# A change to a kernel

A Trainium2 kernel in raw Bass. Each change is traced through the code before it is run; then its result is given, and at the end why.

## The inputs

From the reference program:

~~~python
D_MODEL = 1024
BATCH = 1
SEQ = 256
DEPTH = 2
D_MIX = D_MODEL
N_DIRS = 2
DN_HEADS = 4
DN_DK = 128
DN_DV = 128
DN_KEY = DN_HEADS * DN_DK
DN_VAL = DN_HEADS * DN_DV
DN_CONV = 5
DN_CHUNK = 64
HY_WIDTH = D_MIX - DN_VAL
HY_ORDER = 2
HY_SHORT = 3
HY_EMB = 33
HY_FILTER_HIDDEN = 64
HY_DIRS = 2
HY_FAST_DECAY_PCT = 0.3
HY_SLOW_DECAY_PCT = 1.5
HY_DECAY_TARGET = 1e-2
D_FF = 2816
RMS_EPS = 1e-6
_O_Q = DN_KEY
_O_K = 2 * DN_KEY
_O_V = _O_K + DN_VAL
_O_Z = _O_V + DN_VAL
_O_B = _O_Z + N_DIRS * DN_HEADS
_O_A = _O_B + N_DIRS * DN_HEADS
D_IN = _O_A + 3 * HY_WIDTH
IN_SPLITS = (_O_Q, _O_K, _O_V, _O_Z, _O_B, _O_A)
DA_HEADS = 4
DA_QK_DIM = 64
DA_V_DIM = 2 * DA_QK_DIM
RET_HEADS = 4
RET_QK_DIM = 64
RET_V_DIM = 64
RET_CHUNK = 128
SC_WIDTH = 256
SC_GROUPS = 4
CONV_W = 3
REL_BUCKETS = 32
REL_MAX_DIST = 128
ROPE_THETA = 10000.0
Q_BLOCK = 128
EPS = 1e-6
N_BRANCH = 3
DA_QK_W = DA_HEADS * 2 * DA_QK_DIM
DA_V_W = DA_HEADS * DA_V_DIM
RET_QK_W = RET_HEADS * RET_QK_DIM
def setup_inputs(seed=0):
    out = dict(first_inputs(seed))
    for name, value in second_inputs(seed + 1).items():
        if name != "x":
            out[name + "_2"] = value
    return out
def setup_inputs(seed=0):
    import zlib
    import numpy as np
    out = dict(_drawn_inputs(seed))
    spreads = {}
    factors = {'dn_norm': 3.93,
     'hy_f_freq': 8.0,
     'hy_norm': 2.749,
     'ffn2_norm': 4.392,
     'b_gate_2': 8.0,
     'da_q_norm_g_2': 4.211,
     'da_k_norm_g_2': 4.69,
     'da_subln_g_2': 4.041,
     'ret_norm_g_2': 5.753,
     'sc_conv_b_2': 6.973,
     'ffn_conv_b_2': 7.08}
    for name, (base, spread) in spreads.items():
        noise = np.random.default_rng([zlib.crc32(name.encode()), seed]).standard_normal(out[name].shape)
        drawn = base * np.exp(spread * noise) if base else spread * noise
        out[name] = __import__('jax').numpy.asarray(drawn.astype(out[name].dtype))
    for name, factor in factors.items():
        out[name] = (out[name] * factor).astype(out[name].dtype)
    return out
~~~

## The kernel

This version passes the check below. Parts that the changes do not touch are left out, as marked.

~~~python
import math
from contextlib import ExitStack
import numpy as np
import concourse.bass as bass
import concourse.mybir as mybir
F32 = mybir.dt.float32
F32R = mybir.dt.float32r
I32 = mybir.dt.int32
F16 = mybir.dt.float16
ALU = mybir.AluOpType
ACT = mybir.ActivationFunctionType
AX_X = mybir.AxisListType.X
P = 128
D = 1024
L = 256
RB = L // P
KC = D // P
DEPTH = 2
FF = 2816
NF = FF // P
EPS = 1e-6
KB = 1024
HEADS, DIRS, DN = 4, 2, 512
HYW, EMB, HID = 512, 33, 64
CONV1, CONV_HY = 5, 3
D_IN = 4 * DN + 2 * DIRS * HEADS + 3 * HYW
COL_BA = 4 * DN
COL_HY = COL_BA + 2 * DIRS * HEADS
LEVELS = 7
DA_W, RET_W, SC_W = 512, 256, 256
IN2 = 3 * DA_W + 4 * RET_W + 3 * SC_W + 3 * D
BUCKETS, MAX_DIST = 32, 128
HK = 384
MASKED = -1e30
RAW, SLOTS = 3, 4
HALF = 1024
AHEAD = 3
def kinds1():
    ffn = ["A"] * (2 * NF) + ["B"] * NF
    return ffn + ["A"] * 28 + ["B"] * 8 + ffn
def kinds2():
    return ["A"] * 50 + ["B"] * 16 + ["A"] * (2 * NF) + ["B"] * NF
# ... lines 43 to 45 left out
def constants():
# ... lines 47 to 64 left out
            a = (i // s % 2 == 0) & (j // s == i // s + 1)
            lev.append(a if d == 0 else a.T)
    c["masks"] = np.concatenate([neg, np.stack(lev, 1)], 1).astype(np.float16)
    t, f = np.arange(L, dtype=f8)[:, None], np.arange(L, dtype=f8)[None, :]
    th = 2 * math.pi / (2 * L)
    nyq = np.where(f == 0, np.cos(math.pi * t), 0)
    def six(tt, sign, nq):
        co, si = np.cos(th * tt * f), -sign * np.sin(th * tt * f)
        si[:, 0] = 0
        con = co.copy()
        con[:, 0] = nq
        sin_n = si.copy()
        sin_n[:, 0] = nq
        return [co[:, :P], co[:, P:], si[:, :P], si[:, P:], con[:, :P], sin_n[:, :P]]
    fwd = np.stack(six(t, 1, np.cos(math.pi * t[:, 0])), 1)
    bwd = np.stack(six(t + 1, -1, np.cos(math.pi * (t[:, 0] + 1))), 1)
    bwd[L - 1] = 0
    inv_re = np.cos(th * f.T * t.T) * np.where(f.T == 0, 1, 2) / (2 * L)
    inv_im = -np.sin(th * f.T * t.T) * 2 / (2 * L)
    inv_im[0] = np.cos(math.pi * t[:, 0]) / (2 * L)
    inv = np.concatenate([inv_re, inv_im], 0)
    lay = lambda a: a.reshape(a.shape[0] // P, P, -1).transpose(1, 0, 2)
    c["dft"] = np.concatenate([lay(fwd).reshape(P, -1), lay(bwd[:, :5]).reshape(P, -1),
                               lay(inv).reshape(P, -1)], 1).astype(np.float32)
    tt = np.linspace(0.0, 1.0, L)[:, None]
    bands = (EMB - 1) // 2
    ang = (2 * math.pi / L) * t * np.linspace(1e-4, bands - 1, bands)[None]
    c["feats"] = np.concatenate([tt, np.cos(ang), -np.sin(ang)], 1).T.astype(np.float32).copy()
    deltas = np.abs(np.linspace(math.log(1e-2) / 1.5, math.log(1e-2) / 0.3, HYW))
    c["decay"] = lay(np.exp(-tt * deltas)).astype(np.float32)
    inv_f = 10000.0 ** (-np.arange(32, dtype=f8) / 32)
    an = inv_f[np.arange(P) % 32][:, None] * np.arange(L)[None]
    co, si = np.cos(an), np.sin(an)
    c["rotary"] = np.stack([co, si, co / 8, si / 8], 1).astype(np.float32)
    lg = np.log(1.0 - 2.0 ** (-5.0 - np.arange(4)))
    dm = np.zeros((P, 4, 3 * P))
    for h in range(4):
        dg = np.where(j >= i, np.exp(lg[h] * np.maximum(j - i, 0)), 0)
        dm[:, h] = np.concatenate([dg, np.exp(lg[h] * (P + j - i)), dg], 1)
    c["retdecay"] = dm.astype(np.float32)
    n = np.arange(L)
    half = BUCKETS // 2
    large = half + (np.log(np.maximum(n, 1) / half) / math.log(MAX_DIST / half) * (BUCKETS - half)).astype(int)
    bucket = np.where(n < half, n, np.minimum(large, BUCKETS - 1))
    oh = np.zeros((BUCKETS, HK))
# ... lines 110 to 115 left out
    def __init__(self, sem, per, start=0):
        self.sem, self.per, self.start = sem, per, start
    def due(self, l, k):
        return l * self.per + (self.start + k)
class Chain:
    def __init__(self, sem, start, per):
        self.sem, self.start, self.per, self.n = sem, start, per, 0
    def step(self, l):
        self.n += 1
        return l * self.per + (self.start + self.n)
def emit(nc, ins, out, count):
    steps = {}
    with ExitStack() as ctx:
        def sem(name):
            return ctx.enter_context(nc.semaphore(name))
        def sb(name, shape, dt=F32):
            return ctx.enter_context(nc.sbuf_tensor(name, shape, dt))
        def psum(name, shape):
            return ctx.enter_context(nc.psum_tensor(name, shape, F32))
# ... lines 135 to 145 left out
        cols = sb("cols", [P, P])
# ... lines 147 to 160 left out
        ARENA = 107 * KB
        slab = sb("slab", [P, ARENA // 4])
        at0 = nc.sbuf_base - ARENA
        def at(name, kb, shape, dt=F32):
            n = 4 * int(np.prod(shape[1:]))
            assert kb * KB + n <= ARENA, name
            return nc.alloc_sbuf_tensor_at(name, shape, dt, offset=at0 + int(kb * KB))
        hT_hi = at("hT_hi", 0, [P, NF, L], F32R)
        hT_lo = at("hT_lo", 22, [P, NF, L], F32R)
        sg = at("sg", 44, [P, 2, L])
        hfull = at("hfull", 46, [P, 2, L])
        xn = at("xn", 87, [P, RB, D])
        gconv = at("gconv", 48, [P, 2, L])
        spec = at("spec", 0, [P, 2, 5, HYW])
        filt = at("filt", 20, [P, RB, 4, HYW])
        qkvT = at("qkvT", 20, [P, 12, L])
        zT = at("zT", 32, [P, 4, L])
        hyT = at("hyT", 36, [P, 12, L])
        Ysp = at("Ysp", 36, [P, 4, HYW])
        ytmp = at("ytmp", 44, [P, 2, HYW])
        dft = at("dft", 48, [P, 3840])
        dft_f = dft[:, 0:1536].rearrange("p (r b f) -> p r b f", r=RB, b=6)
        dft_b = dft[:, 1536:2816].rearrange("p (r b f) -> p r b f", r=RB, b=5)
        dft_i = dft[:, 2816:3840].rearrange("p (b t) -> p b t", b=4)
        wfilt = at("wfilt", 63, [HID, 4 * HYW])
        decay = at("decay", 71, [P, RB, HYW])
        hynat = at("hynat", 63, [P, RB, 3, HYW])
        featsT = at("featsT", 99.0, [EMB, L])
        fw = at("fw", 100.0, [HID, 4, HID])
        hdn = at("hdn", 101.0, [HID, L])
        farg = at("farg", 102.0, [HID, 2, L])
        skip = at("skip", 83, [P, 2, HYW])
        zz = at("zz", 103, [P, RB, HYW])
        knat = at("knat", 75, [P, RB, HEADS, P])
        vnat = at("vnat", 79, [P, RB, HEADS, P])
        sq = at("sq", 87, [P, 8, L])
        rr = at("rr", 95, [P, 8, L])
        attnT = at("attnT", 83, [P, 4, 4, P])
        DT = at("DT", 91, [P, 4, 4, P])
        MT = at("MT", 0, [P, 4, 4, P])
        T = at("T", 8, [P, 4, 4, P])
        U = at("U", 36, [P, 4, 4, P])
        Pp = at("Pp", 63, [P, 4, 4, P])
        Mm = at("Mm", 99, [P, 4, 4, P])
        qdecT = at("qdecT", 44, [P, 2, 4, P])
# ... lines 206 to 239 left out
        psA = psum("psA", [P, 4, 512])
        psB = psum("psB", [P, 4, 512])
        def pair(name, per1, per2, start=0, between=0):
            h = sem(name)
            return (Signal(h, per1, start), Signal(h, per2, start + DEPTH * per1 + between))
# ... lines 245 to 260 left out
        out_stored = sem("out_stored")
        n_ss = pair("norm_squares", 6, 4, between=2)
        n_xn = pair("norm_scaled", 12, 8, start=1, between=4)
        n_tp = pair("norm_turned", 12, 8)
        n_hi = pair("norm_hi", 12, 8)
        n_lo = pair("norm_lo", 12, 8)
        f_conv = pair("ffn_conv", 0, NF)
        f_act = pair("ffn_silu", 2 * NF, NF)
        f_prod = pair("ffn_product", 2 * NF, NF)
        f_hi = pair("ffn_hi", 2 * NF, NF)
        f_lo = pair("ffn_lo", 2 * NF, NF)
        def one_stack(per):
            return {k: Signal(sem(k), n) for k, n in per.items()}
        NPAR1, NPAR2 = 20, 14
        s1 = one_stack(dict(
            cols_tp=1, cols=1, wba=1, mlp_mm=3, mlp_arg=3, mlp_sin=3, filt_mm=8, filt=8, spec_mm=10, spec=10,
            conv=24, qkv_silu=12, z_silu=4, ba_mm=1, hy_turned=6, hy_nat=6,
            z_mm=8, y_spec=4, inv_mm=4, zz=4, hy_ss=2, hy_zn=1, hy_back=2, y_hi=5, y_lo=5,
            qk_sq=1, qk_mm=1, qk_root=1, qk_norm=1, kv_turned=4, kv_nat=4,
            g_arg=1, g_exp=1, g_sum=1, g_ln=1, g_ready=1, g_cum=1, g_col=1, g_decays=1, g_neg=1,
            row_mm=4, row_arg=4, row_exp=4, q_exp=2, q_dec=2, kk_mm=1, attn=4, mt=4,
            masked=28, p_mm=28, p_copy=24, tp_mm=24, t_new=24, u_tp=20, u_act=20, u_dve=8,
            v1_mm=2, v1=2, k_dec=2, s_mm=2, s_copy=2, ks_mm=2, rest=2, v2_mm=2, v2=2, o_mm=2,
            o_sq=1, o_ss=1, o_root=1, o_y=1))
        s2 = one_stack(dict(
            cols2_tp=1, cols2=1, lam_sum=1, lam_exp=1, lam=1, ev_act=38, ev_dve=9, rg_sig=2, sc_y=1,
            a_sq=1, a_mm=1, a_root=1, a_qk=1, rot_mm=1, rot=1, sc_mm=8, sc_max=8, sc_exp=8, sc_a=4,
            a_turned=4, a_copy=4, oa_mm=2, oa_sq=1, oa_ss=1, oa_root=1, oa_y=1,
            rs_mm=4, rs_dec=4, or_mm=1, or_sq=1, or_ss=1, or_root=1, or_y=1,
            o_hi=3, o_lo=3, br=24, yb_hi=8, yb_lo=8))
        def chain(name):
            h = sem(name)
            n1, n2, mid = count.get(name, (1, 1, 0))
            return (Chain(h, 0, n1), Chain(h, DEPTH * n1 + mid, n2), Chain(h, DEPTH * n1, 0))
        act_chain, dve_chain = chain("act_chain"), chain("dve_chain")
        def raw_half(s, kind):
            u = raw[:, (s // 2) % RAW, :]
            if kind == "A":
                return u.rearrange("p (c n) -> p c n", c=KC)[:, :, (s % 2) * P:(s % 2 + 1) * P]
            return u[:, (s % 2) * HALF:(s % 2 + 1) * HALF]
        def split_half(t, s, kind):
            v = t[:, s % SLOTS, :]
            return v.rearrange("p (c n) -> p c n", c=KC) if kind == "A" else v
        def product(o, a_hi, a_lo, b_hi, b_lo, start, stop, skip=False):
            nc.tensor.matmul(o, a_lo, b_hi, start=start, stop=False, skip_group_check=skip)
            nc.tensor.matmul(o, a_hi, b_lo, start=False, stop=False, skip_group_check=skip)
            return nc.tensor.matmul(o, a_hi, b_hi, start=False, stop=stop, skip_group_check=skip)
        def layer(ap, l):
            v = ap[bass.ds(l, 1)]
            return v.rearrange("o a -> (o a)") if len(ap.shape) == 2 else v.rearrange("o a b -> (o a) b")
        scratch = nc.dram_tensor("bias_rows", (4, HK), F32, kind="Internal").ap()
        block = ctx.enter_context(nc.Block())
        @block.sync
        def _(sp):
            def unit(l, st, u, src):
                sp.wait_ge(lo_done[st].sem, lo_done[st].due(l, 2 * u + 2 - 2 * RAW))
                dst = raw[:, u % RAW, :].rearrange("p (c n) -> p c n", c=src.shape[1])
                sp.dma_start(dst, src).then_inc(raw_loaded[u % RAW][st].sem, 16)
            def columns(w, l, c0):
                return w[bass.ds(l, 1), :, c0:c0 + 2 * P].rearrange("o (c p) n -> p (o c) n", p=P)
            def two_rows(w, l, r0):
                return w[bass.ds(l, 1), r0:r0 + 2 * P, :].rearrange("o (c p) n -> p (o c) n", p=P)
            def param(dst, src):
                sp.dma_start(dst, src).then_inc(param_loaded, 16)
            def load_gain(st, l, q, w):
                sp.wait_ge(n_xn[st].sem, n_xn[st].due(l, 4 * q))
                sp.dma_start(gain[:, :], layer(w, l).partition_broadcast(P)).then_inc(gain_loaded[st].sem, 16)
            def ffn_units(st, l, u0, wg, wu, wd, up0=0, next_gain=None):
                for j in range(NF // 2):
                    unit(l, st, u0 + 2 * j, columns(wg, l, 2 * P * j))
                    unit(l, st, u0 + 2 * j + 1, columns(wu, l, up0 + 2 * P * j))
                    if st == 0 and u0 == 0 and j == 0:
                        layer_params1(l)
                    if next_gain is not None and j == 4:
                        load_gain(st, l, 1, next_gain)
                for j in range(NF // 2):
                    unit(l, st, u0 + NF + j, two_rows(wd, l, 2 * P * j))
# ... lines 338 to 412 left out
        def _(act):
            A = nc.scalar.activation
            def round_half(st, l, n):
                kinds = (KIND1, KIND2)[st]
                if n >= len(kinds):
                    return
                if n % 2 == 0:
                    arrived = raw_loaded[n // 2 % RAW][st]
                    act.wait_ge(arrived.sem, arrived.due(l, 16 * (n // 2 // RAW + 1)))
                act.wait_ge(half_used[st].sem, half_used[st].due(l, n + 1 - SLOTS))
                A(split_half(w_hi, n, kinds[n]), raw_half(n, kinds[n]), ACT.Copy).then_inc(hi_done[st].sem, 1)
            def root(l, ch, dst, src, scale, bias):
                A(dst, src, ACT.Ln, scale=scale, bias=bias).then_inc(ch.sem, 1)
                act.wait_ge(ch.sem, ch.step(l))
                return A(dst, dst, ACT.Exp, scale=-0.5)
            def norm_stats(st, l, x0):
                for rb in range(RB):
                    act.wait_ge(x_ready[st].sem, x_ready[st].due(l, x0 + 2 * (rb + 1)))
                    A(xn[:, rb, :], x[:, rb, :], ACT.Square, accum_out=ss[:, rb:rb + 1]).then_inc(n_ss[st].sem, 1)
            def norm_out(st, l, q):
                for i in range(4):
                    act.wait_ge(n_tp[st].sem, n_tp[st].due(l, 4 * q + i + 1))
                    A(xT_hi[:, 2 * i:2 * i + 2, :], psA[:, i, :].rearrange("p (c n) -> p c n", c=2),
                      ACT.Copy).then_inc(n_hi[st].sem, 1)
# ... lines 437 to 443 left out
                            A(sg[:, i, :], psA[:, i, 0:L], ACT.Silu).then_inc(f_act[st].sem, 1)
                        else:
                            act.wait_ge(f_conv[st].sem, f_conv[st].due(l, NF * f + n + 1))
                            A(sg[:, i, :], gconv[:, i, :], ACT.Silu).then_inc(f_act[st].sem, 1)
                    for i in range(2):
                        n = 2 * j + i
                        round_half(st, l, s0 + 4 * j + 2 + i + AHEAD)
                        act.wait_ge(f_prod[st].sem, f_prod[st].due(l, NF * f + n + 1))
                        A(hT_hi[:, n, :], hfull[:, i, :], ACT.Copy).then_inc(f_hi[st].sem, 1)
                    if st == 0 and f == 0 and j in (2, 4, 6):
                        mlp_sin(l, j // 2 - 1)
                for k in range(NF):
                    round_half(st, l, s0 + 2 * NF + k + AHEAD)
            def mlp_sin(l, k):
                act.wait_ge(s1["mlp_arg"].sem, s1["mlp_arg"].due(l, k + 1))
                A(hdn[:, :], farg[:, 0, :], ACT.Sin).then_inc(s1["mlp_sin"].sem, 1)
            def stack1_mixer(l):
                ch = act_chain[0]
                g = lambda a, b: small[:, a:b]
                for k in range(10):
                    act.wait_ge(s1["spec_mm"].sem, s1["spec_mm"].due(l, k + 1))
                    A(spec[:, k // 5, k % 5, :], psA[:, k % 4, :], ACT.Copy).then_inc(s1["spec"].sem, 1)
                norm_out(0, l, 1)
                for i in range(28):
                    round_half(0, l, 66 + i + AHEAD)
                    if i < 12:
                        act.wait_ge(s1["conv"].sem, s1["conv"].due(l, i + 1))
                        A(qkvT[:, i, :], qkvT[:, i, :], ACT.Silu).then_inc(s1["qkv_silu"].sem, 1)
                    if i >= 24:
                        act.wait_ge(half_used[0].sem, half_used[0].due(l, 66 + i + 1))
                        A(zT[:, i - 24, :], psA[:, i % 4, 0:L], ACT.Silu).then_inc(s1["z_silu"].sem, 1)
# ... lines 475 to 480 left out
                for b in range(4):
                    if b % 2 == 0:
                        act.wait_ge(s1["hy_back"].sem, s1["hy_back"].due(l, b // 2 + 1))
                    A(xT_hi[:, 4 + b, :], psA[:, b // 2, (b % 2) * L:(b % 2 + 1) * L], ACT.Copy,
                      scale=cols[:, 109 + b:110 + b]).then_inc(s1["y_hi"].sem, 1)
                act.wait_ge(s1["qkv_silu"].sem, s1["qkv_silu"].due(l, 12))
                A(sq[:, :, :], qkvT[:, 0:8, :], ACT.Square).then_inc(s1["qk_sq"].sem, 1)
# ... lines 488 to 533 left out
            def stack2_mixer(l):
# ... lines 535 to 539 left out
                for i in range(50):
# ... lines 541 to 555 left out
                    elif i >= 26:
                        act.wait_ge(half_used[1].sem, half_used[1].due(l, i + 1))
                        A(gates[:, i - 26, :], ps, ACT.Sigmoid, bias=cols[:, 12 + i - 26:13 + i - 26]).then_inc(done, 1)
                act.wait_ge(s2["ev_act"].sem, s2["ev_act"].due(l, 38))
                A(sq2[:, :, :], qkT[:, :, :], ACT.Square).then_inc(s2["a_sq"].sem, 1)
# ... lines 561 to 620 left out
        def _(pool):
            pool.sem_inc(lo_done[0].sem, 2 * RAW)
            pool.dma_start(masks[:, :, :], ins["c_masks"]).then_inc(tables_loaded, 16)
            pool.dma_start(dft[:, :], ins["c_dft"]).then_inc(tables_loaded, 16)
            pool.wait_ge(bias_row, 1)
            pool.dma_start(scratch, brow[:, :]).then_inc(bias_stored, 16)
# ... lines 627 to 636 left out
        def _(dve):
            V = nc.vector
            def inverse_root(l, ch, dst, total, scale):
                as_int = dst.bitcast(I32)
                V.tensor_scalar(nv, total, scale, EPS, ALU.mult, ALU.add).then_inc(ch.sem, 1)
                dve.wait_ge(ch.sem, ch.step(l))
                V.tensor_scalar(as_int, nv.bitcast(I32), 1, None, ALU.logical_shift_right).then_inc(ch.sem, 1)
# ... lines 644 to 647 left out
                for k in range(3):
# ... lines 649 to 651 left out
                    dve.wait_ge(ch.sem, ch.step(l))
                    V.scalar_tensor_tensor(dst, ny, 1.5, dst, ALU.add, ALU.mult).then_inc(ch.sem, 1)
                    dve.wait_ge(ch.sem, ch.step(l))
            def norm_scale(st, l, q):
                dve.wait_ge(n_ss[st].sem, n_ss[st].due(l, 2 * q + 2))
                inverse_root(l, dve_chain[st], rstd, ss, 1.0 / D)
                dve.wait_ge(gain_loaded[st].sem, gain_loaded[st].due(l, 16 * (q + 1)))
                for c in range(2):
                    v = slice(c * 512, (c + 1) * 512)
                    for rb in range(RB):
                        V.scalar_tensor_tensor(xn[:, rb, v], x[:, rb, v], rstd[:, rb:rb + 1], gain[:, v],
                                               ALU.mult, ALU.mult).then_inc(n_xn[st].sem, 1)
            def norm_rest(st, l, q):
                for i in range(4):
                    dve.wait_ge(n_hi[st].sem, n_hi[st].due(l, 4 * q + i + 1))
                    v = xT_hi[:, 2 * i:2 * i + 2, :].bitcast(F32)
                    V.tensor_tensor(xT_lo[:, 2 * i:2 * i + 2, :], psA[:, i, :].rearrange("p (c n) -> p c n", c=2), v,
                                    ALU.subtract).then_inc(n_lo[st].sem, 1)
            def add_to_x(st, l, s, scale):
                dve.wait_ge(half_used[st].sem, half_used[st].due(l, s + 1))
                for rb in range(RB):
                    for c in range(2):
                        v = x[:, rb, c * 512:(c + 1) * 512]
                        V.scalar_tensor_tensor(v, psB[:, 2 * rb + c, :], scale, v, ALU.mult, ALU.add)\
                            .then_inc(x_ready[st].sem, 1)
            def ffn(st, l, f, s0):
                ch = dve_chain[st]
                def convolve(n, i):
                    dve.wait_ge(half_used[st].sem, half_used[st].due(l, s0 + 4 * (n // 2) + i + 1))
                    ps, o = psA[:, i, 0:L], gconv[:, i, :]
                    c = lambda k: cols[:, 36 + k * NF + n:37 + k * NF + n]
                    V.tensor_scalar(o, ps, c(2), cols[:, 102 + n:103 + n], ALU.mult, ALU.add).then_inc(ch.sem, 1)
                    dve.wait_ge(ch.sem, ch.step(l))
                    V.scalar_tensor_tensor(o[:, 1:L], ps[:, 0:L - 1], c(1), o[:, 1:L], ALU.mult, ALU.add).then_inc(ch.sem, 1)
                    dve.wait_ge(ch.sem, ch.step(l))
                    V.scalar_tensor_tensor(o[:, 2:L], ps[:, 0:L - 2], c(0), o[:, 2:L], ALU.mult, ALU.add)\
                        .then_inc(f_conv[st].sem, 1)
# ... lines 689 to 695 left out
                        dve.wait_ge(f_act[st].sem, f_act[st].due(l, NF * f + n + 1))
                        if n >= 2:
                            dve.wait_ge(f_lo[st].sem, f_lo[st].due(l, NF * f + n - 1))
                        V.tensor_tensor(hfull[:, i, :], sg[:, i, :], psA[:, 2 + i, 0:L], ALU.mult).then_inc(f_prod[st].sem, 1)
                    for i in range(2):
                        n = 2 * j + i
                        dve.wait_ge(f_hi[st].sem, f_hi[st].due(l, NF * f + n + 1))
                        V.tensor_tensor(hT_lo[:, n, :], hfull[:, i, :], hT_hi[:, n, :].bitcast(F32), ALU.subtract)\
                            .then_inc(f_lo[st].sem, 1)
                    if st == 0 and f == 0:
                        if j == 0:
                            columns_of_rows(l)
                        if j in (2, 4, 6):
                            mlp_argument(l, j // 2 - 1)
            def columns_of_rows(l):
                dve.wait_ge(s1["cols_tp"].sem, s1["cols_tp"].due(l, 1))
                V.tensor_copy(cols[:, 0:117], psB[:, 2, 0:117]).then_inc(s1["cols"].sem, 1)
            def mlp_argument(l, k):
                ch = dve_chain[0]
                dve.wait_ge(s1["mlp_mm"].sem, s1["mlp_mm"].due(l, k + 1))
                a, n = farg[:, 0, :], farg[:, 1, :]
                big = 12582912.0
                c1 = 6.28125
                c2 = float(np.float32(np.round((2 * math.pi - c1) * 2 ** 20) / 2 ** 20))
                c3 = float(np.float32(2 * math.pi - c1 - c2))
                V.tensor_scalar(a, psB[0:HID, 3, 0:L], cols[0:HID, 113 + k:114 + k],
                                                cols[0:HID, 116:117], ALU.add, ALU.mult).then_inc(ch.sem, 1)
                dve.wait_ge(ch.sem, ch.step(l))
                V.tensor_scalar(n, a, 1 / (2 * math.pi), big, ALU.mult, ALU.add).then_inc(ch.sem, 1)
                dve.wait_ge(ch.sem, ch.step(l))
                V.tensor_scalar(n, n, big, None, ALU.subtract).then_inc(ch.sem, 1)
                dve.wait_ge(ch.sem, ch.step(l))
                for c in (c1, c2, c3):
                    V.scalar_tensor_tensor(a, n, -c, a, ALU.mult, ALU.add).then_inc(ch.sem, 1)
                    dve.wait_ge(ch.sem, ch.step(l))
                pi = float(np.nextafter(np.float32(math.pi), np.float32(0)))
                V.tensor_scalar(a, a, pi, -pi, ALU.min, ALU.max).then_inc(s1["mlp_arg"].sem, 1)
            def filters(l):
                for k in range(8):
                    dve.wait_ge(s1["filt_mm"].sem, s1["filt_mm"].due(l, k + 1))
                    V.tensor_tensor(filt[:, k // 4, k % 4, :], psA[:, k % 4, :], decay[:, k // 4, :], ALU.mult)\
                        .then_inc(s1["filt"].sem, 1)
            def stack1_projections(l):
                ch = dve_chain[0]
                for i in range(24):
                    dve.wait_ge(half_used[0].sem, half_used[0].due(l, 66 + i + 1))
                    ps = psA[:, i % 4, 0:L]
                    if i < 12:
                        o = qkvT[:, i, :]
                        w = [cols[:, k * 12 + i:k * 12 + i + 1] for k in range(CONV1)]
                        V.tensor_scalar(o, ps, w[2], None, ALU.mult).then_inc(ch.sem, 1)
                        dve.wait_ge(ch.sem, ch.step(l))
                    else:
                        b = i - 12
                        o = hyT[:, b, :]
                        w = [cols[:, 60 + k * 12 + b:61 + k * 12 + b] for k in range(CONV_HY)]
                        V.tensor_scalar(o, ps, w[1], cols[:, 96 + b:97 + b], ALU.mult, ALU.add).then_inc(ch.sem, 1)
                        dve.wait_ge(ch.sem, ch.step(l))
                    taps = [k - len(w) // 2 for k in range(len(w)) if k != len(w) // 2]
                    for t in taps:
                        a, z = max(0, -t), L - max(0, t)
                        ins_ = V.scalar_tensor_tensor(o[:, a:z], ps[:, a + t:z + t], w[t + len(w) // 2], o[:, a:z],
                                                      ALU.mult, ALU.add)
                        if t == taps[-1]:
                            ins_.then_inc(s1["conv"].sem, 1)
                        else:
                            ins_.then_inc(ch.sem, 1)
                            dve.wait_ge(ch.sem, ch.step(l))
            def hyena(l):
                ch = dve_chain[0]
                for o in range(2):
                    src = (hynat[:, :, 0, :], zz[:, :, :])[o]
                    for b in range(2):
# ... lines 769 to 783 left out
                        dve.wait_ge(ch.sem, ch.step(l))
                        V.tensor_tensor(Ysp[:, 2 + b, :], Ysp[:, 2 + b, :], ytmp[:, 1, :], ALU.add).then_inc(s1["y_spec"].sem, 1)
                    for rb in range(RB):
                        V.tensor_tensor(ytmp[:, rb, :], src[:, rb, :], skip[:, o, :], ALU.mult).then_inc(ch.sem, 1)
                        dve.wait_ge(ch.sem, ch.step(l))
                        dve.wait_ge(s1["inv_mm"].sem, s1["inv_mm"].due(l, 2 * o + rb + 1))
                        V.tensor_tensor(ytmp[:, rb, :], ytmp[:, rb, :], psB[:, 1 + rb, :], ALU.add).then_inc(ch.sem, 1)
                        dve.wait_ge(ch.sem, ch.step(l))
                        V.tensor_tensor(zz[:, rb, :], ytmp[:, rb, :], hynat[:, rb, 1 + o, :], ALU.mult).then_inc(s1["zz"].sem, 1)
# ... lines 793 to 797 left out
                for b in range(4):
                    dve.wait_ge(s1["y_hi"].sem, s1["y_hi"].due(l, b // 2 * 2 + 2))
                    V.scalar_tensor_tensor(xT_lo[:, 4 + b, :], psA[:, b // 2, (b % 2) * L:(b % 2 + 1) * L],
                                           cols[:, 109 + b:110 + b], xT_hi[:, 4 + b, :].bitcast(F32),
                                           ALU.mult, ALU.subtract).then_inc(s1["y_lo"].sem, 1)
            def deltanet(l):
                ch = dve_chain[0]
# ... lines 805 to 807 left out
                for rb in range(RB):
                    V.tensor_tensor(g(16 + 8 * rb, 24 + 8 * rb), ba[:, rb, 8:16], g(8, 16), ALU.add).then_inc(ch.sem, 1)
                    dve.wait_ge(ch.sem, ch.step(l))
                V.scalar_tensor_tensor(g(32, 48), g(16, 32), -1.0, g(16, 32), ALU.mult, ALU.max).then_inc(s1["g_arg"].sem, 1)
                dve.wait_ge(s1["g_exp"].sem, s1["g_exp"].due(l, 1))
                V.tensor_scalar(g(64, 80), g(48, 64), 1.0, None, ALU.add).then_inc(s1["g_sum"].sem, 1)
                dve.wait_ge(s1["g_sum"].sem, s1["g_sum"].due(l, 1))
                V.tensor_scalar(g(96, 112), g(64, 80), 1.0, None, ALU.subtract).then_inc(ch.sem, 1)
                dve.wait_ge(ch.sem, ch.step(l))
                V.tensor_tensor(g(96, 112), g(48, 64), g(96, 112), ALU.subtract).then_inc(ch.sem, 1)
                dve.wait_ge(ch.sem, ch.step(l))
                V.reciprocal(g(112, 128), g(64, 80)).then_inc(ch.sem, 1)
# ... lines 820 to 822 left out
                dve.wait_ge(s1["g_ln"].sem, s1["g_ln"].due(l, 1))
                V.tensor_tensor(g(128, 144), g(128, 144), g(80, 96), ALU.add).then_inc(ch.sem, 1)
                dve.wait_ge(ch.sem, ch.step(l))
                V.scalar_tensor_tensor(g(128, 144), g(16, 32), 0.0, g(128, 144), ALU.max, ALU.add).then_inc(ch.sem, 1)
                dve.wait_ge(ch.sem, ch.step(l))
                for rb in range(RB):
                    V.scalar_tensor_tensor(g(152 + 8 * rb, 160 + 8 * rb), g(280, 288), -1.0,
                                                           g(128 + 8 * rb, 136 + 8 * rb), ALU.mult, ALU.mult).then_inc(ch.sem, 1)
                    dve.wait_ge(ch.sem, ch.step(l))
                V.tensor_scalar(g(168, 184), g(168, 184), 1.0, None, ALU.add).then_inc(ch.sem, 1)
                dve.wait_ge(ch.sem, ch.step(l))
                V.reciprocal(g(184, 200), g(168, 184)).then_inc(s1["g_ready"].sem, 1)
# ... lines 835 to 838 left out
                dve.wait_ge(ch.sem, ch.step(l))
                V.tensor_tensor(g(216, 232), psB[:, 0, 16:32], g(200, 216), ALU.subtract).then_inc(s1["g_decays"].sem, 1)
                dve.wait_ge(tables_loaded, 32)
                for k in range(4):
# ... lines 843 to 869 left out
                for b in range(LEVELS):
# ... lines 871 to 880 left out
                    for k in range(4):
                        if b == 0:
                            dve.wait_ge(s1["masked"].sem, s1["masked"].due(l, k + 1))
                            V.tensor_tensor(U[:, k, :, :], wide(ident), Mm[:, k, :, :], ALU.subtract).then_inc(s1["u_dve"].sem, 1)
                            dve.wait_ge(s1["p_mm"].sem, s1["p_mm"].due(l, k + 1))
                            V.tensor_tensor(T[:, k, :, :], wide(ident), four(psA[:, k, :]), ALU.subtract).then_inc(s1["t_new"].sem, 1)
                        elif b < LEVELS - 1:
                            dve.wait_ge(s1["tp_mm"].sem, s1["tp_mm"].due(l, 4 * (b - 1) + k + 1))
                            V.tensor_tensor(T[:, k, :, :], T[:, k, :, :], four(psB[:, k, :]), ALU.subtract).then_inc(s1["t_new"].sem, 1)
                        else:
                            dve.wait_ge(s1["tp_mm"].sem, s1["tp_mm"].due(l, 4 * (b - 1) + k + 1))
                            V.tensor_tensor(U[:, k, :, :], U[:, k, :, :], four(psB[:, k, :]), ALU.subtract).then_inc(s1["u_dve"].sem, 1)
                idx = lambda d, c, h: 8 * c + 4 * d + h
                for d in range(DIRS):
# ... lines 895 to 918 left out
                dve.wait_ge(s1["o_root"].sem, s1["o_root"].due(l, 1))
                V.scalar_tensor_tensor(orr[:, :, :], orr[:, :, :], cols[:, 108:109], zT[:, :, :], ALU.mult, ALU.mult).then_inc(ch.sem, 1)
                dve.wait_ge(ch.sem, ch.step(l))
                V.tensor_tensor(oy[:, :, :], orr[:, :, :], psA[:, 0:2, :].rearrange("p a (b n) -> p (a b) n", b=2), ALU.mult)\
                    .then_inc(s1["o_y"].sem, 1)
                dve.wait_ge(s1["y_hi"].sem, s1["y_hi"].due(l, 5))
                V.tensor_tensor(xT_lo[:, 0:4, :], oy[:, :, :], xT_hi[:, 0:4, :].bitcast(F32), ALU.subtract).then_inc(s1["y_lo"].sem, 1)
            def stack2_mixer(l):
                ch = dve_chain[1]
                g = lambda a, b: small[:, a:b]
                dve.wait_ge(s2["cols2_tp"].sem, s2["cols2_tp"].due(l, 1))
                V.tensor_copy(cols[:, 0:124], psB[:, 0, 0:124]).then_inc(s2["cols2"].sem, 1)
                dve.wait_ge(param_loaded, l * (16 * NPAR2) + 16 * (DEPTH * NPAR1 + NPAR2))
                lp = g(0, 256).rearrange("p (a b n) -> p a b n", a=2, b=2)
                lq = g(256, 384).rearrange("p (a n) -> p a n", a=2)
                V.tensor_tensor(lq, lp[:, :, 0, :], lp[:, :, 1, :], ALU.mult).then_inc(ch.sem, 1)
                dve.wait_ge(ch.sem, ch.step(l))
                V.tensor_reduce(stat[:, 26:28], lq, AX_X, ALU.add).then_inc(s2["lam_sum"].sem, 1)
                dve.wait_ge(s2["lam_exp"].sem, s2["lam_exp"].due(l, 1))
                V.tensor_tensor(stat[:, 30:31], stat[:, 29:30], stat[:, 28:29], ALU.subtract).then_inc(ch.sem, 1)
                dve.wait_ge(ch.sem, ch.step(l))
                V.tensor_tensor(stat[:, 30:31], stat[:, 30:31], stat[:, 24:25], ALU.subtract).then_inc(ch.sem, 1)
                dve.wait_ge(ch.sem, ch.step(l))
                dve.wait_ge(s2["cols2"].sem, s2["cols2"].due(l, 1))
                V.tensor_tensor(stat[:, 31:32], cols[:, 3:4], stat[:, 25:26], ALU.mult).then_inc(ch.sem, 1)
                dve.wait_ge(ch.sem, ch.step(l))
                done = s2["ev_dve"].sem
# ... lines 946 to 963 left out
                for b in range(2):
                    w = lambda k: cols[:, 4 + 2 * k + b:5 + 2 * k + b]
                    o, v = sco[:, b, :], scx[:, b, :]
                    V.tensor_scalar(o, v, w(2), cols[:, 10 + b:11 + b], ALU.mult, ALU.add).then_inc(ch.sem, 1)
                    dve.wait_ge(ch.sem, ch.step(l))
                    V.scalar_tensor_tensor(o[:, 1:L], v[:, 0:L - 1], w(1), o[:, 1:L], ALU.mult, ALU.add).then_inc(ch.sem, 1)
                    dve.wait_ge(ch.sem, ch.step(l))
                    V.scalar_tensor_tensor(o[:, 2:L], v[:, 0:L - 2], w(0), o[:, 2:L], ALU.mult, ALU.add).then_inc(ch.sem, 1)
                    dve.wait_ge(ch.sem, ch.step(l))
                    ins_ = V.tensor_tensor(o, o, scb[:, b, :], ALU.mult)
# ... lines 974 to 1012 left out
                dve.wait_ge(s2["o_hi"].sem, s2["o_hi"].due(l, 1))
                V.tensor_tensor(xT_lo[:, 6:8, :], sco[:, :, :], xT_hi[:, 6:8, :].bitcast(F32), ALU.subtract).then_inc(s2["o_lo"].sem, 1)
                for h in range(4):
                    dve.wait_ge(s2["rs_mm"].sem, s2["rs_mm"].due(l, h + 1))
# ... lines 1017 to 1020 left out
                dve.wait_ge(s2["o_hi"].sem, s2["o_hi"].due(l, 2))
                V.tensor_tensor(xT_lo[:, 0:4, :], rr2[:, 0:4, :], xT_hi[:, 0:4, :].bitcast(F32), ALU.subtract).then_inc(s2["o_lo"].sem, 1)
                dve.wait_ge(s2["or_root"].sem, s2["or_root"].due(l, 1))
                V.scalar_tensor_tensor(rr2[:, 4:6, :], rr2[:, 4:6, :], cols[:, 2:3], rg[:, :, :], ALU.mult, ALU.mult).then_inc(ch.sem, 1)
                dve.wait_ge(ch.sem, ch.step(l))
                V.tensor_tensor(rr2[:, 4:6, :], rr2[:, 4:6, :], psA[:, 0, :].rearrange("p (b n) -> p b n", b=2), ALU.mult).then_inc(s2["or_y"].sem, 1)
                dve.wait_ge(s2["o_hi"].sem, s2["o_hi"].due(l, 3))
                V.tensor_tensor(xT_lo[:, 4:6, :], rr2[:, 4:6, :], xT_hi[:, 4:6, :].bitcast(F32), ALU.subtract).then_inc(s2["o_lo"].sem, 1)
                for r in range(3):
                    dve.wait_ge(half_used[1].sem, half_used[1].due(l, (53, 55, 57)[r] + 1))
                    for n in range(KC):
                        ps = (psA, psB)[n // 4][:, n % 4, 0:L]
                        if r == 0:
                            V.tensor_tensor(yacc[:, n, :], gates[:, n, :], ps, ALU.mult).then_inc(s2["br"].sem, 1)
                        else:
                            V.tensor_tensor(ytm[:, n % 2, :], gates[:, 8 * r + n, :], ps, ALU.mult).then_inc(ch.sem, 1)
                            dve.wait_ge(ch.sem, ch.step(l))
                            V.tensor_tensor(yacc[:, n, :], yacc[:, n, :], ytm[:, n % 2, :], ALU.add).then_inc(s2["br"].sem, 1)
                for n in range(KC):
                    dve.wait_ge(s2["yb_hi"].sem, s2["yb_hi"].due(l, n + 1))
                    V.tensor_tensor(yT_lo[:, n, :], yacc[:, n, :], yT_hi[:, n, :].bitcast(F32), ALU.subtract).then_inc(s2["yb_lo"].sem, 1)
            V.memset(rows[:, :], 0.0)
            for col, value in ((eps, EPS), (eps64, 64 * EPS), (eps128, 128 * EPS)):
                ins_ = V.memset(col, value)
            ins_.then_inc(setup, 1)
            V.memset(brow[:, L:HK], MASKED)
            dve.wait_ge(bias_mm, 1)
            V.tensor_copy(brow[:, 0:L], psB[0:4, 0, 0:L]).then_inc(bias_row, 1)
            dve.wait_ge(x_loaded, 16)
            dve.sem_inc(x_ready[0].sem, 4)
            dve.sem_inc(n_xn[0].sem, 1)
            with dve.Fori(0, DEPTH) as l:
                norm_scale(0, l, 0)
                norm_rest(0, l, 0)
                dve.wait_ge(param_loaded, l * (16 * NPAR1) + 16 * NPAR1)
                V.tensor_copy(wba_hi[:, :, :], w_ba[:, :, :]).then_inc(dve_chain[0].sem, 1)
                dve.wait_ge(dve_chain[0].sem, dve_chain[0].step(l))
                V.tensor_tensor(wba_lo[:, :, :], w_ba[:, :, :], wba_hi[:, :, :].bitcast(F32), ALU.subtract).then_inc(s1["wba"].sem, 1)
                ffn(0, l, 0, 0)
                add_to_x(0, l, 65, 0.5)
# ... lines 1061 to 1091 left out
        def _(pe):
            M = nc.tensor.matmul
            def turn_x(st, l, q):
                for i in range(4):
                    if i % 2 == 0:
                        pe.wait_ge(n_xn[st].sem, n_xn[st].due(l, 4 * q + 2 + i))
                    for kc in (2 * i, 2 * i + 1):
                        for rb in range(RB):
                            c = (kc % 2) * L + rb * P
                            ins_ = nc.tensor.transpose(psA[:, i, c:c + P], xn[:, rb, kc * P:(kc + 1) * P], ident)
                    ins_.then_inc(n_tp[st].sem, 1)
            def project_T(st, l, s, o, q=None):
                pe.wait_ge(lo_done[st].sem, lo_done[st].due(l, s + 1))
                hi, lo = split_half(w_hi, s, "A"), split_half(w_lo, s, "A")
                for kc in range(KC):
                    if q is not None and kc % 2 == 0:
                        pe.wait_ge(n_lo[st].sem, n_lo[st].due(l, 4 * q + kc // 2 + 1))
                    ins_ = product(o, hi[:, kc, :], lo[:, kc, :], xT_hi[:, kc, :], xT_lo[:, kc, :], kc == 0, kc == KC - 1)
                ins_.then_inc(half_used[st].sem, 1)
            def project_two(st, l, s, o):
                pe.wait_ge(lo_done[st].sem, lo_done[st].due(l, s + 2))
                two = lambda w: w[:, s % SLOTS:s % SLOTS + 2, :].rearrange("p s (c n) -> p s c n", c=KC)
                hi, lo = two(w_hi), two(w_lo)
                for rb in range(RB):
                    t = slice(rb * P, (rb + 1) * P)
                    for kc in range(KC):
                        ins_ = product(o[:, rb * L:(rb + 1) * L], xT_hi[:, kc, t], xT_lo[:, kc, t], hi[:, :, kc, :], lo[:, :, kc, :],
                                       kc == 0, kc == KC - 1)
                ins_.then_inc(half_used[st].sem, 2)
# ... lines 1121 to 1144 left out
                        project_T(st, l, s0 + 4 * j + 2 + i, psA[:, 2 + i, 0:L])
                    if st == 0 and f == 0:
                        if j == 0:
                            turn_rows1(l)
                        if j in (1, 3, 5):
                            mlp(l, j // 2)
                into_x(st, l, s0 + 2 * NF, hT_hi, hT_lo, f_lo[st], NF * f)
            def turn_rows1(l):
                pe.wait_ge(param_loaded, l * (16 * NPAR1) + 16 * NPAR1)
                nc.tensor.transpose(psB[:, 2, 0:117], rows[0:117, :], ident[0:117, 0:117]).then_inc(s1["cols_tp"].sem, 1)
            def mlp(l, k):
                if k == 0:
                    pe.wait_ge(s1["cols"].sem, s1["cols"].due(l, 1))
                else:
                    pe.wait_ge(s1["mlp_sin"].sem, s1["mlp_sin"].due(l, k))
                n, rhs = (EMB, featsT[:, :]) if k == 0 else (HID, hdn[:, :])
                M(psB[:, 3, 0:L], fw[0:n, k:k + 2, :].rearrange("p a b -> p (a b)"), rhs, start=True, stop=True)\
                    .then_inc(s1["mlp_mm"].sem, 1)
            def filters(l):
                pe.wait_ge(s1["mlp_sin"].sem, s1["mlp_sin"].due(l, 3))
                for k in range(8):
                    if k >= 4:
                        pe.wait_ge(s1["filt"].sem, s1["filt"].due(l, k - 3))
                    rb, n = k // 4, k % 4
                    M(psA[:, n, :], hdn[:, rb * P:(rb + 1) * P], wfilt[:, n * HYW:(n + 1) * HYW], start=True, stop=True)\
                        .then_inc(s1["filt_mm"].sem, 1)
                pe.wait_ge(tables_loaded, 32)
                for k in range(10):
                    o, b = k // 5, k % 5
                    pe.wait_ge(s1["filt"].sem, s1["filt"].due(l, 8))
                    if k >= 4:
                        pe.wait_ge(s1["spec"].sem, s1["spec"].due(l, k - 3))
                    for n, (table, d) in enumerate(((dft_f, 0), (dft_b, 1))):
                        for rb in range(RB):
                            ins_ = M(psA[:, k % 4, :], table[:, rb, b, :], filt[:, rb, 2 * d + o, :],
                                     start=(n == 0 and rb == 0), stop=(n == 1 and rb == 1))
                    ins_.then_inc(s1["spec_mm"].sem, 1)
                pe.wait_ge(s1["spec"].sem, s1["spec"].due(l, 10))
            def stack1_projections(l):
                for i in range(28):
                    if 4 <= i < 28:
                        pe.wait_ge(s1["conv"].sem, s1["conv"].due(l, i - 3))
                    project_T(0, l, 66 + i, psA[:, i % 4, 0:L], 1 if i == 0 else None)
                    if i == 11:
                        pe.wait_ge(s1["wba"].sem, s1["wba"].due(l, 1))
                        for rb in range(RB):
                            t = slice(rb * P, (rb + 1) * P)
                            for kc in range(KC):
                                ins_ = product(psB[:, 0, 16 * rb:16 * rb + 16], xT_hi[:, kc, t], xT_lo[:, kc, t],
                                               wba_hi[:, kc, :], wba_lo[:, kc, :], kc == 0, kc == KC - 1)
                        ins_.then_inc(s1["ba_mm"].sem, 1)
                pe.wait_ge(s1["conv"].sem, s1["conv"].due(l, 24))
                for k in range(6):
                    if k >= 3:
                        pe.wait_ge(s1["hy_nat"].sem, s1["hy_nat"].due(l, k - 2))
                    for b in range(4):
                        ins_ = nc.tensor.transpose(psB[:, 1 + k % 3, b * P:(b + 1) * P],
                                                   hyT[:, 4 * (k // 2) + b, (k % 2) * P:(k % 2 + 1) * P], ident)
                    ins_.then_inc(s1["hy_turned"].sem, 1)
# ... lines 1204 to 1448 left out
_INS = ["x", "ffn1_norm", "ffn1_w_gate", "ffn1_w_up", "ffn1_w_down", "mix_norm", "w_in", "dn_conv", "dn_a_log",
# ... lines 1450 to 1455 left out
def kernel(**inputs):
# ... lines 1457 to 1462 left out
    for last in (False, True):
        nc = bacc.Bacc("TRN2", target_bir_lowering=False, num_devices=1)
        ins = {n: nc.dram_tensor("in_" + n, a.shape, mybir.dt.from_np(a.dtype), kind="ExternalInput").ap()
               for n, a in arrays.items()}
        out = nc.dram_tensor("out_x", (1, L, D), F32, kind="ExternalOutput").ap()
# ... lines 1468 to 1471 left out
~~~

## The check

Each version is built for the chip and then run in the instruction-level simulator with its race detector on. The run must end, and the outputs must be finite and agree with the reference within bounds. A version can fail by a data race, a semaphore race, a deadlock, NaN or inf, wrong values, a read of memory that it has not written, or a refusal by the build. The simulator fills memory that was never written with NaN and refuses most reads of bytes that still belong to an earlier tile.

## Change 1, to the kernel above

~~~diff
--- before.py
+++ after.py
@@ -77,21 +77,19 @@
         sin_n[:, 0] = nq
         return [co[:, :P], co[:, P:], si[:, :P], si[:, P:], con[:, :P], sin_n[:, :P]]
     fwd = np.stack(six(t, 1, np.cos(math.pi * t[:, 0])), 1)
-    bwd = np.stack(six(t + 1, -1, np.cos(math.pi * (t[:, 0] + 1))), 1)
-    bwd[L - 1] = 0
     inv_re = np.cos(th * f.T * t.T) * np.where(f.T == 0, 1, 2) / (2 * L)
     inv_im = -np.sin(th * f.T * t.T) * 2 / (2 * L)
     inv_im[0] = np.cos(math.pi * t[:, 0]) / (2 * L)
     inv = np.concatenate([inv_re, inv_im], 0)
     lay = lambda a: a.reshape(a.shape[0] // P, P, -1).transpose(1, 0, 2)
-    c["dft"] = np.concatenate([lay(fwd).reshape(P, -1), lay(bwd[:, :5]).reshape(P, -1),
-                               lay(inv).reshape(P, -1)], 1).astype(np.float32)
+    c["dft"] = np.concatenate([lay(fwd).reshape(P, -1), lay(inv).reshape(P, -1)], 1).astype(np.float32)
     tt = np.linspace(0.0, 1.0, L)[:, None]
     bands = (EMB - 1) // 2
     ang = (2 * math.pi / L) * t * np.linspace(1e-4, bands - 1, bands)[None]
     c["feats"] = np.concatenate([tt, np.cos(ang), -np.sin(ang)], 1).T.astype(np.float32).copy()
     deltas = np.abs(np.linspace(math.log(1e-2) / 1.5, math.log(1e-2) / 0.3, HYW))
-    c["decay"] = lay(np.exp(-tt * deltas)).astype(np.float32)
+    dec = np.exp(-tt * deltas)
+    c["decay"] = lay(np.stack([dec, np.roll(dec, 1, 0)], 1)).reshape(P, RB, DIRS, HYW).astype(np.float32)
     inv_f = 10000.0 ** (-np.arange(32, dtype=f8) / 32)
     an = inv_f[np.arange(P) % 32][:, None] * np.arange(L)[None]
     co, si = np.cos(an), np.sin(an)
@@ -178,16 +176,16 @@
         hyT = at("hyT", 36, [P, 12, L])
         Ysp = at("Ysp", 36, [P, 4, HYW])
         ytmp = at("ytmp", 44, [P, 2, HYW])
-        dft = at("dft", 48, [P, 3840])
+        dft = at("dft", 48, [P, 2560])
         dft_f = dft[:, 0:1536].rearrange("p (r b f) -> p r b f", r=RB, b=6)
-        dft_b = dft[:, 1536:2816].rearrange("p (r b f) -> p r b f", r=RB, b=5)
-        dft_i = dft[:, 2816:3840].rearrange("p (b t) -> p b t", b=4)
+        dft_i = dft[:, 1536:2560].rearrange("p (b t) -> p b t", b=4)
         wfilt = at("wfilt", 63, [HID, 4 * HYW])
-        decay = at("decay", 71, [P, RB, HYW])
+        decay = at("decay", 71, [P, RB, DIRS, HYW])
+        even = at("even", 36, [P, RB, 2, HYW])
         hynat = at("hynat", 63, [P, RB, 3, HYW])
         featsT = at("featsT", 99.0, [EMB, L])
         fw = at("fw", 100.0, [HID, 4, HID])
-        hdn = at("hdn", 101.0, [HID, L])
+        hdn = at("hdn", 105.0, [HID, L + 1])
         farg = at("farg", 102.0, [HID, 2, L])
         skip = at("skip", 83, [P, 2, HYW])
         zz = at("zz", 103, [P, RB, HYW])
@@ -273,7 +271,7 @@
             return {k: Signal(sem(k), n) for k, n in per.items()}
         NPAR1, NPAR2 = 20, 14
         s1 = one_stack(dict(
-            cols_tp=1, cols=1, wba=1, mlp_mm=3, mlp_arg=3, mlp_sin=3, filt_mm=8, filt=8, spec_mm=10, spec=10,
+            cols_tp=1, cols=1, wba=1, mlp_mm=3, mlp_arg=3, mlp_sin=3, filt_mm=8, filt=8, even=4, odd=4, spec_mm=10, spec=10,
             conv=24, qkv_silu=12, z_silu=4, ba_mm=1, hy_turned=6, hy_nat=6,
             z_mm=8, y_spec=4, inv_mm=4, zz=4, hy_ss=2, hy_zn=1, hy_back=2, y_hi=5, y_lo=5,
             qk_sq=1, qk_mm=1, qk_root=1, qk_norm=1, kv_turned=4, kv_nat=4,
@@ -456,7 +454,7 @@
                     round_half(st, l, s0 + 2 * NF + k + AHEAD)
             def mlp_sin(l, k):
                 act.wait_ge(s1["mlp_arg"].sem, s1["mlp_arg"].due(l, k + 1))
-                A(hdn[:, :], farg[:, 0, :], ACT.Sin).then_inc(s1["mlp_sin"].sem, 1)
+                A(hdn[:, 1:L + 1], farg[:, 0, :], ACT.Sin).then_inc(s1["mlp_sin"].sem, 1)
             def stack1_mixer(l):
                 ch = act_chain[0]
                 g = lambda a, b: small[:, a:b]
@@ -733,8 +731,15 @@
             def filters(l):
                 for k in range(8):
                     dve.wait_ge(s1["filt_mm"].sem, s1["filt_mm"].due(l, k + 1))
-                    V.tensor_tensor(filt[:, k // 4, k % 4, :], psA[:, k % 4, :], decay[:, k // 4, :], ALU.mult)\
+                    V.tensor_tensor(filt[:, k // 4, k % 4, :], psA[:, k % 4, :], decay[:, k // 4, k % 4 // 2, :], ALU.mult)\
                         .then_inc(s1["filt"].sem, 1)
+                for k in range(4):
+                    rb, o = k // 2, k % 2
+                    dve.wait_ge(s1["filt"].sem, s1["filt"].due(l, 4 * rb + 4))
+                    f, b = filt[:, rb, o, :], filt[:, rb, 2 + o, :]
+                    V.tensor_tensor(even[:, rb, o, :], f, b, ALU.add).then_inc(s1["even"].sem, 1)
+                    dve.wait_ge(s1["even"].sem, s1["even"].due(l, k + 1))
+                    V.tensor_tensor(b, f, b, ALU.subtract).then_inc(s1["odd"].sem, 1)
             def stack1_projections(l):
                 ch = dve_chain[0]
                 for i in range(24):
@@ -1040,6 +1045,7 @@
                     dve.wait_ge(s2["yb_hi"].sem, s2["yb_hi"].due(l, n + 1))
                     V.tensor_tensor(yT_lo[:, n, :], yacc[:, n, :], yT_hi[:, n, :].bitcast(F32), ALU.subtract).then_inc(s2["yb_lo"].sem, 1)
             V.memset(rows[:, :], 0.0)
+            V.memset(hdn[:, 0:1], 0.0)
             for col, value in ((eps, EPS), (eps64, 64 * EPS), (eps128, 128 * EPS)):
                 ins_ = V.memset(col, value)
             ins_.then_inc(setup, 1)
@@ -1157,7 +1163,7 @@
                     pe.wait_ge(s1["cols"].sem, s1["cols"].due(l, 1))
                 else:
                     pe.wait_ge(s1["mlp_sin"].sem, s1["mlp_sin"].due(l, k))
-                n, rhs = (EMB, featsT[:, :]) if k == 0 else (HID, hdn[:, :])
+                n, rhs = (EMB, featsT[:, :]) if k == 0 else (HID, hdn[:, 1:L + 1])
                 M(psB[:, 3, 0:L], fw[0:n, k:k + 2, :].rearrange("p a b -> p (a b)"), rhs, start=True, stop=True)\
                     .then_inc(s1["mlp_mm"].sem, 1)
             def filters(l):
@@ -1166,18 +1172,18 @@
                     if k >= 4:
                         pe.wait_ge(s1["filt"].sem, s1["filt"].due(l, k - 3))
                     rb, n = k // 4, k % 4
-                    M(psA[:, n, :], hdn[:, rb * P:(rb + 1) * P], wfilt[:, n * HYW:(n + 1) * HYW], start=True, stop=True)\
+                    t0 = rb * P + (1 if n < 2 else 0)
+                    M(psA[:, n, :], hdn[:, t0:t0 + P], wfilt[:, n * HYW:(n + 1) * HYW], start=True, stop=True)\
                         .then_inc(s1["filt_mm"].sem, 1)
                 pe.wait_ge(tables_loaded, 32)
                 for k in range(10):
                     o, b = k // 5, k % 5
-                    pe.wait_ge(s1["filt"].sem, s1["filt"].due(l, 8))
+                    pe.wait_ge(s1["odd"].sem, s1["odd"].due(l, 4))
                     if k >= 4:
                         pe.wait_ge(s1["spec"].sem, s1["spec"].due(l, k - 3))
-                    for n, (table, d) in enumerate(((dft_f, 0), (dft_b, 1))):
-                        for rb in range(RB):
-                            ins_ = M(psA[:, k % 4, :], table[:, rb, b, :], filt[:, rb, 2 * d + o, :],
-                                     start=(n == 0 and rb == 0), stop=(n == 1 and rb == 1))
+                    for rb in range(RB):
+                        src = filt[:, rb, 2 + o, :] if b in (2, 3) else even[:, rb, o, :]
+                        ins_ = M(psA[:, k % 4, :], dft_f[:, rb, b, :], src, start=(rb == 0), stop=(rb == RB - 1))
                     ins_.then_inc(s1["spec_mm"].sem, 1)
                 pe.wait_ge(s1["spec"].sem, s1["spec"].due(l, 10))
             def stack1_projections(l):
~~~

### Trace

1. The hunks, in order.
- constants: `bwd` is dropped; `c["dft"]` shrinks to 1536 + 1024 = 2560 columns; `c["decay"]` becomes [P, RB, 2, HYW], with direction 1 rolled one row down.
- Arena: `dft` [P, 2560] at 48 KB, `dft_i` at columns 1536:2560; `decay` doubles at 71 KB; new `even` at 36 KB; `hdn` moves from 101 KB to 105 KB and gains one column.
- `s1` gains semaphores `even=4`, `odd=4`.
- ACT `mlp_sin` writes `hdn[:, 1:L + 1]`.
- DVE `filters`: `decay` indexed by `k % 4 // 2`; four new add/subtract pairs write `even` and `filt[:, rb, 2 + o, :]`.
- DVE preamble: `V.memset(hdn[:, 0:1], 0.0)`, once, before `Fori`.
- PE `mlp` reads `hdn[:, 1:L + 1]`.
- PE `filters`: stationary window `t0`; the spectrum matmuls wait on `odd`, read `even` or `filt`, and use `dft_f` only, two matmuls per psA bank.

2. Is the algebra preserved? Old table `bwd` row t holds cos(θ(t+1)f) and +sin(θ(t+1)f), with row L−1 zeroed. Define b'[t] = b[t−1] and b'[0] = 0. The real part becomes Σ cos(θtf)(f + b')[t]. The imaginary part becomes Σ −sin(θtf)(f − b')[t]. Blocks b = 0, 1, 4 of `six` are cosine blocks and read `even`; b = 2, 3 are `si` blocks and read the difference. The Nyquist column of `con` turns cos π(t+1) into cos πt on b'. Old b[255] was dropped by the zero row, and b' stops at b[254]. This matches, on the condition that b'[0] is zero.

3. The windows. For n = 0, 1: `t0` = 1 (rb 0) and 129 (rb 1), so columns 1..128 and 129..256 are the true hdn rows 0..255; the width L + 1 = 257 covers column 256. For n = 2, 3: `t0` = 0 and 128, giving row t = hdn[t−1], and row 0 is column 0 of `hdn`. The rolled decay has row t = dec[t−1] and row 0 = dec[255], which is finite and nonzero. So b'[0] is zero only if `hdn[:, 0:1]` is zero. The index `k % 4 // 2` gives 0,0,1,1 for k = 0..3 and again for k = 4..7, as `filt` index 2·d + o requires.

4. Shapes. `np.stack([...], 1)` is [256, 2, 512]; `lay` gives [128, 2, 1024]; the reshape gives [128, 2, 2, 512], the same as the tile. `dft` is 2560 × 4 = 10240 bytes, 48–58 KB, below `wfilt` at 63. The `decay` load is in the left-out layer_params1; its destination slice is not guessed at.

5. Bytes of `hdn`. It starts at 105 × 1024 = 107520 and needs 257 × 4 = 1028 bytes, ending at 108548; ARENA is 109568, so the assert holds. Which printed tiles cover byte 107520? `zz` at 103 KB, [P, 2, 512] fp32, spans 105472..109568; `zz[:, 1, :]` starts at 105472 + 2048 = 107520 exactly. `Mm` at 99 KB, 8192 bytes, spans 101376..109568; `Mm[:, 3, :, :]` starts at 101376 + 6144 = 107520. Both tiles use all 128 partitions, so both cover column 0 of `hdn` on partitions 0..63. `farg` ends at 104 KB and is clear of it.

6. Who writes `hdn[:, 0:1]` before each read? Layer 0: the memset in the preamble writes it. The reads are the PE matmuls with k = 2 and k = 3, `t0` = 0. The memset carries no increment of its own; the last memset of the group increments `setup`. The Trainium skill (PSUM — Partial Sum Buffer) states that the VectorE queue is strict FIFO and that an engine-attached update fires on that instruction's completion. Many DVE increments follow it, and PE waits on `mlp_sin` ≥ 3, which follows DVE's `mlp_arg`. The waits on `setup` are not printed. In layer 0 the column holds zero, and the remaining doubt is small.

7. Layer 1. After the layer 0 filters, `hyena(0)` runs `V.tensor_tensor(zz[:, rb, :], ytmp[:, rb, :], hynat[:, rb, 1 + o, :], ALU.mult)` with rb = 1, for o = 0 and o = 1. Element 0 of that row is byte 107520. `deltanet(0)` reads `Mm[:, k, :, :]` for k = 0..3, so the `Mm` tile, written in left-out lines, holds those bytes too. The memset stands before `with dve.Fori(0, DEPTH) as l` and runs once. In layer 1 `mlp_sin` rewrites only columns 1..256. The layer 1 matmuls k = 2 and k = 3 then read `hdn[:, 0:128]`, whose column 0 was last written under the name `zz` or `Mm`, never again under `hdn`. The old code had no such hole: `A(hdn[:, :], ...)` rewrote the whole tile in every layer before any read. This read of another tile's bytes occurs on every schedule, and the simulator refuses it.

8. What would the values be if the read went through? With `Mm` as last writer, element 0 is the (p, 0) entry of a masked level matrix; its mask and direction are partly left out, so it may or may not be zero. With `zz` as last writer it is nonzero and b'[0] is wrong. This comes after the refusal in step 7.

9. `decay` now spans 71–79 KB. It overlaps `hynat` (63–75) as before and now also `knat` (75–79). Could the layer 1 load of `decay` meet a layer 0 read of `knat`? `layer_params1(l)` is issued after `unit(l, st, 1, ...)`, which waits `lo_done` at due(l, 2·1 + 2 − 6), a weight slot from the end of the previous layer's last FFN. That lies after deltanet of layer 0 through the chain of weight halves. `knat` is written after `conv` ≥ 24, later than the last `filt` product. No conflict from the printed lines.

10. `even` spans 36–44 KB: rb 0 at 36–40 and rb 1 at 40–44. `filt` spans 20–36 KB, so the two are disjoint. `even` covers the top of `hT_lo` (22–44). `filt` already covers 20–36 of the `hT` tiles. The first `even` write follows DVE's wait on `filt_mm`, incremented by PE matmuls; the Trainium skill (TensorE: Matmul & The Clock Gate) states that matmuls start and end in program order, so earlier `into_x` reads are complete if `filters` follows the FFN on PE; that call order is left out. Later `hyT` writes at 36 KB wait on `half_used`, from PE after `pe.wait_ge(spec, due(l, 10))`.

11. The new semaphores. k = 0 waits `filt` ≥ 4, k = 2 waits `filt` ≥ 8 (layer 1: 12, 16). Each subtract waits `even` ≥ k + 1, so the add has read `b` before it is overwritten. PE waits `odd` ≥ 4 (layer 1: 8); each `odd` increment follows its `even` wait, and `odd` 3 and 4 follow `filt` ≥ 8, so the psA banks are drained, which replaces the removed `filt` ≥ 8 wait. Counts are 4 per layer, as declared. PE's k ≥ 4 waits on `filt` k − 3 are met inside DVE's first loop, so no cycle forms.

12. Legality. The new DVE operands are fp32 SBUF tiles starting at partition 0. The stationary window is 64 × 128 fp32 at an offset of 4 bytes, which is element aligned. Each psA group starts with `start=(rb == 0)` on a full bank of 512 columns. Two more semaphores are a small addition to a total that cannot be formed here.

13. Weighing. Layer 0 should run clean. The certain fault is step 7: column 0 of `hdn` is zeroed once, shares bytes with `zz[:, 1, :]` and `Mm[:, 3]`, and is read in layer 1 without a new write. Wrong values rank second, as they would show only at the final comparison. A race report on the unsignalled memset is possible but less likely. The forecast is a refused read of another tile's bytes.

Verdict before the run: it reads memory that it has not written, or goes out of bounds (chance of passing: 9 in 100).

### Result

The version read memory that it had not written, or went out of bounds.

~~~text
RuntimeError: Attempt to read data for sbuf tensor hdn_69 (id: 45) accessed memory that's potentially conflicting with
  - Mm_83 (line 165, 
~~~

## Trying a fix

Step 7 found it. The read of `hdn_69` fits column 0, which the single memset never renews, and `Mm_83` fits `Mm` at 99 KB, whose k = 3 part starts at byte 107520. The message is cut at line 165. The zero must be rewritten in every layer.

~~~diff
--- before.py
+++ after.py
@@ -713,4 +713,7 @@
                 dve.wait_ge(s1["mlp_mm"].sem, s1["mlp_mm"].due(l, k + 1))
                 a, n = farg[:, 0, :], farg[:, 1, :]
+                if k == 0:
+                    V.memset(hdn[:, 0:1], 0.0).then_inc(ch.sem, 1)
+                    dve.wait_ge(ch.sem, ch.step(l))
                 big = 12582912.0
                 c1 = 6.28125
@@ -1046,5 +1049,4 @@
                     V.tensor_tensor(yT_lo[:, n, :], yacc[:, n, :], yT_hi[:, n, :].bitcast(F32), ALU.subtract).then_inc(s2["yb_lo"].sem, 1)
             V.memset(rows[:, :], 0.0)
-            V.memset(hdn[:, 0:1], 0.0)
             for col, value in ((eps, EPS), (eps64, 64 * EPS), (eps128, 128 * EPS)):
                 ins_ = V.memset(col, value)
~~~

The zero now follows `mlp_mm` in each layer, by when PE has passed the previous layer's `Mm` reads, and it reaches PE through `mlp_arg` and `mlp_sin`. One increment and one `ch.step` are added; the chain total likely comes from the first of the two build passes. What remains is a left-out tile or load on bytes of `hdn`, `even` or the larger `decay`, which the first fault could have hidden. Chance of passing: 86 in 100.

The patched version passed the check.

The pass confirms that a zero rewritten in each layer lets the filters read column 0; it was not run on a chip. This is a cure: PE reads a fresh zero, and nothing of the change is given up but the preamble memset. The `k == 0` wait adds a little order on DVE, and no run tested it alone. The `k` = 1 or 2 call would serve as well. The forecast's chain total rested on left-out lines.

## Why change 1 failed

The deciding rule is the simulator's: most reads of bytes last written under another tile are refused, and this matmul's read of `hdn` is one of them. In the passing kernel `hdn`, then at 101 KB, also lay wholly inside `Mm`, and was protected by `A(hdn[:, :], ...)`, which rewrote the whole tile in each layer before the filters read it.

On a chip the read would take `Mm`'s leftover element and multiply it into row 0 of the backward filter; whether that element is zero depends on left-out mask lines, so harm is not settled (not run).

The trace in hindsight. Steps 5 and 7 decided it, and both hold. Of step 7's "`zz` or `Mm`", the printed part of the message names `Mm`. No race was reported on the unsignalled preamble memset (step 6's doubt), but the run stopped at the refused read. The patched version keeps the `decay`, `even` and semaphore edits and passes, so the check accepts steps 4 and 9 to 11, which rested partly on left-out lines (layer_params1, the call order of `filters`). Step 8's wrong-values risk is the same column; the repair removes it, and its size was not run.

To carry over. When a change adds a pad column that is initialised once outside a layer loop, compute its arena bytes and list every tile placed over them; if one is written inside the loop and the pad is read after that write, either rewrite the pad in each trip before its read or place it on bytes that no other tile uses.
